# A change to a kernel

A Trainium2 kernel in raw Bass. Each change is traced through the code before it is run; then its result is given, and at the end why.

## The inputs

From the reference program:

~~~python
D_MODEL = 1024
BATCH = 1
SEQ = 256
DEPTH = 2
N_MIXERS = 2
N_CONV = (DEPTH + 1) // 2
N_ATTN = DEPTH // 2
CONV_WIDTH = 31
N_HEADS = 8
HEAD_DIM = D_MODEL // (2 * N_HEADS)
V_DIM = 2 * HEAD_DIM
Q_BLOCK = 128
NUM_BUCKETS = 32
MAX_EXACT = NUM_BUCKETS // 2
MAX_DISTANCE = 128
D_FF = int(math.ceil(8 * D_MODEL / 3 / 256) * 256)
PLE_DIM = 256
EPS = 1e-6
DEPTH_2 = 1
CHUNK = 64
SGU_BLOCK = 128
D_A = 1024
A_GROUPS = 8
A_GROUP_DIM = D_A // A_GROUPS
D_B = 1024
POOL_WINDOWS = (2, 4, 8, 16)
B_GROUPS = len(POOL_WINDOWS)
B_GROUP_DIM = D_B // B_GROUPS
D_C = 1024
CONV_WIDTH_2 = 3
N_BRANCH = 3
SPLIT_SIZES = (D_A, D_A, D_A, D_B, D_B, D_C, D_C, D_C, D_C, N_BRANCH * D_MODEL)
N_IN = sum(SPLIT_SIZES)
SPLIT_OFFSETS = tuple(int(o) for o in np.cumsum(SPLIT_SIZES)[:-1])
RMS_EPS = 1e-6
LN_EPS = 1e-5
_drawn_inputs = setup_inputs
def setup_inputs(seed=0):
    out = dict(first_inputs(seed))
    for name, value in second_inputs(seed + 1).items():
        if name != "x":
            out[name + "_2"] = value
    return out
def setup_inputs(seed=0):
    import zlib
    import numpy as np
    out = dict(_drawn_inputs(seed))
    spreads = {}
    factors = {'conv_b_pw1': 3.064,
     'conv_ln_b': 3.394,
     'attn_q_norm_g': 2.681,
     'attn_k_norm_g': 2.743,
     'attn_lambda_k2': 4.135,
     'ple_norm_g': 5.14,
     'sgu_ln_g_2': 8.0,
     'sgu_ln_b_2': 48.807,
     'sgu_b_2': 8.0,
     'pool_b_2': 8.0,
     'pool_scale_2': 3.62,
     'conv_b_2': 50.073,
     'attn_lambda_k1': 2.856}
    for name, (base, spread) in spreads.items():
        noise = np.random.default_rng([zlib.crc32(name.encode()), seed]).standard_normal(out[name].shape)
        drawn = base * np.exp(spread * noise) if base else spread * noise
        out[name] = __import__('jax').numpy.asarray(drawn.astype(out[name].dtype))
    for name, factor in factors.items():
        out[name] = (out[name] * factor).astype(out[name].dtype)
    return out
~~~

## The kernel

This version passes the check below. Parts that the changes do not touch are left out, as marked.

~~~python
import math
from contextlib import ExitStack
import numpy as np
import concourse.bass as bass
from concourse import mybir
F32 = mybir.dt.float32
F32R = mybir.dt.float32r
I32 = mybir.dt.int32
ALU = mybir.AluOpType
ACT = mybir.ActivationFunctionType
AX = mybir.AxisListType.X
P = 128
SEQ, D = 256, 1024
TT = SEQ // P
KB = D // P
DFF = 2816
PLE = 256
TAPS = 31
# ... lines 19 to 21 left out
EPS = 1e-6
# ... lines 23 to 28 left out
GU = DFF // 256
# ... lines 30 to 33 left out
G, NPIECE = {}, 0
for _name, _n in STREAM:
    G[_name] = NPIECE
# ... lines 37 to 42 left out
for _name, _n in [("conv_g", 8), ("b_a", 8), ("b_g", 8), ("dw_b", 8), ("ln_g", 8), ("ln_b", 8), ("ffn_g0", 8),
                  ("ffn_g1", 8), ("ple_g0", 8), ("ple_g1", 8), ("attn_g", 8), ("norm_g2", 8), ("c3_w", 24),
                  ("c3_b", 8), ("q_g", 1), ("k_g", 1), ("sub_g", 1), ("sgu_b", 8), ("dw_w", 8 * TAPS)]:
    PCOL[_name] = PCOLS
    PCOLS += _n
CONV_PE = 5
# ... lines 49 to 55 stand in the diff
    ctx = ExitStack()
    with ctx:
        def sb(name, shape, dt=F32):
            return ctx.enter_context(nc.sbuf_tensor(name, shape, dt))
        def sem(name):
            return ctx.enter_context(nc.semaphore(name))
# ... lines 62 to 65 left out
        x_hi = sb("x_hi", [P, KB, SEQ], F32R)
        x_lo = sb("x_lo", [P, KB, SEQ], F32R)
        z_hi = sb("z_hi", [P, KB, SEQ], F32R)
        z_lo = sb("z_lo", [P, KB, SEQ], F32R)
# ... lines 70 to 72 left out
        st = sb("st", [P, 96])
        st2 = sb("st2", [P, 64])
# ... lines 75 to 81 left out
        banks = [ctx.enter_context(nc.psum_tensor(f"bank{b}", [P, 512], F32)) for b in range(8)]
        def view(off, *dims):
            n = int(np.prod(dims))
            assert off + n <= NA
            v = arena[:, off:off + n]
            if len(dims) == 1:
                return v
            names = "abc"[:len(dims)]
            return v.rearrange(f"p ({' '.join(names)}) -> p {' '.join(names)}",
                               **{c: d for c, d in zip(names, dims)})
# ... lines 92 to 95 left out
        y_odd = view(9968, 2, SEQ)
# ... lines 97 to 99 left out
        sq_x = view(6384, TT, D)
        row_b2 = view(8432, D)
        p_t0 = view(9456, 2, SEQ)
        sig = view(10480, 2, SEQ)
# ... lines 104 to 110 stand in the diff
        prod_t = view(3072, 2, 512)
        junk = view(4096, D)
        wt = view(1024, 2, 384)
        sq_o = view(1792, 2, P)
# ... lines 115 to 154 left out
        dve_step, pool_step = sem("dve_step"), sem("pool_step")
        ev = {}
        def S(name):
            if name not in ev:
                ev[name] = sem(name)
# ... lines 160 to 166 stand in the diff
            return prm[:, PCOL[name] + i:PCOL[name] + i + n]
        filled = {}
        jobs = {}
        job_no = {}
        block = ctx.enter_context(nc.Block())
        @block.sync
        def _(sp):
# ... lines 174 to 183 left out
        def bcast(src, i, n=1):
# ... lines 185 to 187 left out
        def _(pe):
# ... lines 189 to 194 left out
            def end(key, b, ins, piece=None, release=None):
                if release is None:
                    frees[b] += 1
                    release = (bank_free[b], frees[b])
                if piece is None:
                    ins.then_inc(pe_filled, 1)
                    count["filled"] += 1
                    filled[key] = (pe_filled, count["filled"], b, release)
                else:
                    ins.then_inc(w_used, 1)
                    filled[key] = (w_used, piece + 1, b, release)
                released[b] = release
            def mm3(dst, s_hi, s_lo, m_hi, m_lo, first, last):
                pe.matmul(dst, s_hi, m_hi, start=first, stop=False)
                pe.matmul(dst, s_hi, m_lo, start=False, stop=False)
                return pe.matmul(dst, s_lo, m_hi, start=False, stop=last)
            def tok(ap, k, t):
                return ap[:, k, t * P:(t + 1) * P]
            def wait_job(*keys):
                for key in keys:
# ... lines 215 to 226 stand in the diff
                            c = slice(k * 512, (k + 1) * 512)
                            ins = mm3(banks[b][:, :], tok(a_hi, 4 * a + k, t), tok(a_lo, 4 * a + k, t),
                                      w_hi[:, s, c], w_lo[:, s, c], a == 0 and k == 0, a == 1 and k == 3)
                        if a == 1:
                            end((key, t), b, ins, g0 + 1 if t == 1 else None, release(t) if release else None)
                        elif t == 1:
                            ins.then_inc(w_used, 1)
                        for step in hooks.get((a, t), ()):
                            step()
                    if a == 0 and between:
                        between()
            def transpose_job(key, src, wait, gain):
                pe.wait_ge(*wait)
                n = job_no[key] = len(job_no)
                b = 2 + n % 2
# ... lines 242 to 261 stand in the diff
                lo_ready(pe, g)
                for t in range(TT):
                    for n in range(2):
# ... lines 265 to 273 left out
            def feature_piece(key, g, b, release=None, ready=None):
                lo_ready(pe, g)
                begin(b)
                for c in range(2):
                    for k in range(KB):
                        if ready and c == 0 and k % 4 == 0:
                            ready(k // 4)
                        w = slice(k * 256 + c * P, k * 256 + (c + 1) * P)
                        ins = mm3(banks[b][:, c * SEQ:(c + 1) * SEQ], w_hi[:, g % SPLIT, w], w_lo[:, g % SPLIT, w],
# ... lines 283 to 289 stand in the diff
                    n = job_no[("hid", layer, i)] = len(job_no)
                    b = 2 + n % 2
                    begin(b)
                    for t in range(TT):
                        pe.wait_ge(S("hidden"), 2 * (GU * layer + i) + t + 1)
# ... lines 295 to 299 left out
                def down(q):
                    for a in range(2 if q < 5 else 1):
                        i = 2 * q + a
                        g = g0 + (down_at(q) + a if q < 5 else 32)
                        wait_job(("hid", layer, i))
                        lo_ready(pe, g)
# ... lines 306 to 311 stand in the diff
                                    c = slice(k * D + n * 512, k * D + (n + 1) * 512)
                                    zk = (2 * i + k) % KB
                                    ins = mm3(banks[b][:, :], tok(z_hi, zk, t), tok(z_lo, zk, t),
                                              w_hi[:, g % SPLIT, c], w_lo[:, g % SPLIT, c],
                                              i == 0 and k == 0, i == GU - 1 and k == 1)
# ... lines 317 to 323 left out
                for i in range(GU):
                    token_chunk(("gu", layer, i), g0 + gu_at(i), x_hi, x_lo, ready=ready_from(m) if i == 0 else None,
                                release=lambda t: (S("hidden"), 2 * (GU * layer + i) + t + 1),
                                between=(lambda: hidden_job(i - 1)) if i else None,
                                hooks=later(m, 1) if i == 0 else {})
# ... lines 329 to 339 stand in the diff
                    pe.transpose(banks[b][:, 0:P], ident[:, :], ident[:, :])
            def keep_busy(times, b):
                begin(b)
                for _ in range(times):
                    pe.matmul(banks[b][:, 0:P], ones[:, :], ident[:, :], start=True, stop=True)
# ... lines 345 to 353 left out
            def pw1(f):
                q = PW_AT[f]
                feature_piece(("pw1", f), G["pw1"] + q, (0, 1, 4, 7)[q % 4], (S("u"), q + 1),
                              ready=(lambda n: wait_job(("x", n, 0), ("x", n, 1))) if q == 0 else None)
# ... lines 358 to 370 left out
            def mean_of(f, first=False, last=False):
                if first:
                    begin(0)
                if f < CONV_PE:
                    pe.wait_ge(S("conv"), f + 1)
# ... lines 376 to 397 left out
            for f in range(KB):
                pe.wait_ge(S("y_sq"), f // 2 + 1)
                ins = pe.matmul(banks[7][:, 0:SEQ], inv_d, sq[:, f, :], start=f == 0, stop=f == KB - 1)
# ... lines 401 to 410 stand in the diff
                def go():
                    j, b0 = hd % 4, 4 + 2 * (hd % 2)
                    for c in range(2):
# ... lines 414 to 458 left out
            token_chunk(("q", 1), g + 4, x_hi, x_lo,
                        hooks={(0, 1): [qk_jobs(0, 0)], (1, 0): [qk_jobs(0, 1)], (1, 1): [group_logits(0), logits(1)]})
            token_chunk(("k", 1), g + 6, x_hi, x_lo,
                        hooks={(0, 0): [logits(2)], (0, 1): [weights(0)], (1, 0): [logits(3)]})
            token_chunk(("v", 0), g + 8, x_hi, x_lo, release=lambda t: (S("v_copied"), t + 1),
                        hooks={(0, 0): [weights(1)], (0, 1): [qk_jobs(1, 0)], (1, 0): [weights(2)]})
            token_chunk(("v", 1), g + 10, x_hi, x_lo, release=lambda t: (S("v_copied"), t + 3),
                        hooks={(0, 0): [qk_jobs(1, 1)], (0, 1): [group_logits(4), logits(5)],
                               (1, 0): [weights(3), logits(6)], (1, 1): [weights(4), logits(7)]})
            for step in (values(0), weights(5), values(1), weights(6), values(2), weights(7), values(3)):
                step()
            def o_jobs(n):
# ... lines 471 to 480 stand in the diff
                for n in range(2):
                    token_chunk((name, n), G[name] + 2 * n, x_hi, x_lo,
                                ready=ready_from(5) if name == "av" and n == 0 else None,
                                hooks=later(5, 1) if name == "av" and n == 0 else {})
# ... lines 485 to 490 left out
            pe.wait_ge(S("sgu_masked"), 1)
            pe.wait_ge(S("sgu_ready"), 2)
            for t in range(TT):
                for q in range(2):
# ... lines 495 to 500 left out
                    end(("mixed", t, q), b, ins)
            token_chunk(("az", 1), G["az"] + 2, x_hi, x_lo)
            def y_jobs(name, src, n):
                def go():
                    for t in range(TT):
# ... lines 506 to 513 stand in the diff
            for n in range(2):
                token_chunk(("wa", n), G["wa"] + 2 * n, z_hi, z_lo, ready=job_ready("ya") if n == 0 else None,
                            hooks={(0, 0): [y_jobs("ya", au, 1)]} if n == 0 else {})
            for n in range(2):
                token_chunk(("bp", n), G["bp"] + 2 * n, x_hi, x_lo)
# ... lines 519 to 523 left out
            for f in range(KB):
# ... lines 525 to 528 left out
                dst = banks[b][:, (f % 2) * SEQ:(f % 2 + 1) * SEQ]
# ... lines 530 to 552 left out
            for n in range(2):
                token_chunk(("wb", n), G["wb"] + 2 * n, z_hi, z_lo, ready=job_ready("yb") if n == 0 else None,
                            hooks={(0, 0): [y_jobs("yb", au, 1)]} if n == 0 else {})
            for j in range(KB):
                for a in range(2):
                    feature_piece(("cc", j, a), G["cc"] + 2 * j + a, 4 + (2 * j + a) % 4,
# ... lines 559 to 565 stand in the diff
            for n in range(2):
                token_chunk(("wout", n), G["wout"] + 2 * n, x_hi, x_lo, ready=job_ready("merged") if n == 0 else None,
                            hooks={(0, 0): [y_jobs("merged", merged, 1)]} if n == 0 else {},
                            release=h_release(6, n))
        def take(eng, key):
            s, v, b, _ = filled[key]
            eng.wait_ge(s, v)
            return banks[b], bank_free[b]
        def freed(eng, key):
            eng.wait_ge(*filled[key][3])
        @block.gpsimd
        def _(pool):
            n = [0]
            def link(ins):
                n[0] += 1
                ins.then_inc(pool_step, 1)
                pool.wait_ge(pool_step, n[0])
# ... lines 583 to 587 left out
            pool.memset(u_pad[:, :, 0:TAPS - 1], 0.0).then_inc(S("consts"), 1)
# ... lines 589 to 591 left out
            pool.dma_start(lam_t[:, :, :], bass.AP(lam_rows.tensor, 0, [[0, P], [HD, 4], [1, HD]])).then_inc(S("ld_lam"), 16)
            pool.wait_ge(S("x_ss"), 2)
            link(pool.tensor_scalar(st2[:, 60:62], st[:, 80:82], 1.0 / D, EPS, ALU.mult, ALU.add))
            pool.tensor_tensor(st2[:, 48:50], st2[:, 60:62], st2[:, 56:58], ALU.pow).then_inc(S("x_r"), 1)
# ... lines 596 to 622 stand in the diff
            pool.dma_start(pool_row, bcast(rows, 3, 2)).then_inc(S("ld_pool"), 16)
            for t in range(TT):
                for q in range(2):
                    freed(pool, ("mixed", t, q))
            pool.dma_start(final_row, bcast(rows, 5)).then_inc(S("ld_final"), 16)
            for t in range(TT):
                pool.wait_ge(S("h_ss"), 27 + t)
                link(pool.tensor_tensor(st[:, 8 + t:9 + t], st[:, t:t + 1], st[:, 2 + t:3 + t], ALU.add))
                link(pool.tensor_scalar(st2[:, 58 + t:59 + t], st[:, 8 + t:9 + t], 1.0 / D, EPS, ALU.mult, ALU.add))
                pool.tensor_tensor(st2[:, 12 + t:13 + t], st2[:, 58 + t:59 + t], st2[:, 56:57], ALU.pow).then_inc(S("out_r"), 1)
        @block.scalar
        def _(act):
            fed = [0]
            def feed(to):
                while fed[0] <= min(to, NPIECE - 1):
                    g = fed[0]
                    act.wait_ge(raw_loaded[g % RAW], 16 * (g // RAW + 1))
                    if g >= SPLIT:
                        act.wait_ge(w_used, g - SPLIT + 1)
                    act.activation(w_hi[:, g % SPLIT, :], raw[:, g % RAW, :], ACT.Copy).then_inc(hi_done, 1)
                    fed[0] += 1
            def ahead(g):
                feed(g + SPLIT - 1)
            tables = [0]
            def table(func):
# ... lines 648 to 657 stand in the diff
            def h_stats(m, n):
                for t in range(TT):
                    act.wait_ge(S("h_done"), 4 * m + 2 * n + t + 1)
                    if 4 * m + 2 * n >= 2:
                        act.wait_ge(S("h_ss"), 4 * m + 2 * n + t - 1)
                    act.activation((junk if m < 6 else junk_f)[:, t * 512:(t + 1) * 512], h[:, t, n * 512:(n + 1) * 512],
                                   ACT.Square, accum_out=st[:, 4 * (m % 2) + 2 * n + t:4 * (m % 2) + 2 * n + t + 1]) \
                       .then_inc(S("h_ss"), 1)
            def plain_hi(key, dst, k0, w):
                bank, _ = take(act, ("tr",) + key)
                src = bank[:, :].rearrange("p (k c) -> p k c", k=4)
                act.activation(dst[:, k0:k0 + 4, w], src, ACT.Copy).then_inc(S("t_hi"), 1)
            def ffn(layer, m):
                g0 = G[f"ffn{layer}"]
                def hidden_hi(i):
                    bank, _ = take(act, ("tr", "hid", layer, i))
                    k0 = (2 * i) % KB
                    act.activation(z_hi[:, k0:k0 + 2, :], bank[:, :].rearrange("p (k s) -> p k s", k=2),
                                   ACT.Copy).then_inc(S("t_hi"), 1)
                for i in range(GU):
# ... lines 678 to 682 left out
                    else:
                        act.wait_ge(S("r_done"), m + 1)
                    for t in range(TT):
                        bank, _ = take(act, (("gu", layer, i), t))
                        if i:
                            act.wait_ge(S("hidden"), 2 * (GU * layer + i - 1) + t + 1)
                        act.activation(silu_t[:, t, :], bank[:, 0:256], ACT.Silu,
                                       scale=st2[:, 2 * m + t:2 * m + t + 1]).then_inc(S("silu"), 1)
# ... lines 691 to 703 left out
            def ple(layer, m):
                g0 = G[f"ple{layer}"]
                for n in range(2):
# ... lines 707 to 711 left out
                    for t in range(TT):
                        bank, free = take(act, (("ple", layer, n), t))
                        if n == 0 and t == 0:
                            act.wait_ge(S("r_done"), m + 1)
                        if n:
                            act.wait_ge(S("gate_used"), 4 * layer + t + 1)
                        act.activation(gate_t[:, t, :], bank[:, :], ACT.Sigmoid,
                                       scale=st2[:, 2 * m + t:2 * m + t + 1]).then_inc(free, 1)
                h_stats(m + 1, 1)
                h_split(m + 1, 1)
            def p_split(layer):
                act.wait_ge(S(f"ld_p{layer}"), 16)
                act.activation(z_hi[:, KB - 2:KB, :], p_t1[:, :, :] if layer else p_t0, ACT.Copy).then_inc(S("p_hi"), 1)
            def proj_copy(layer):
                for t in range(TT):
                    for n in range(2):
                        bank, free = take(act, ("proj", layer, t, n))
                        act.activation(pp[:, t, n * 512:(n + 1) * 512], bank[:, :], ACT.Copy).then_inc(free, 1)
# ... lines 730 to 736 left out
            act.activation(x_s[:, 0, :], h[:, 0, :], ACT.Copy, scale=st2[:, 48:49]).then_inc(S("x_scaled"), 1)
# ... lines 738 to 743 left out
            def sigmoid(f):
                q = PW_AT[f]
                bank, _ = take(act, ("pw1", f))
# ... lines 747 to 762 left out
            def conv_out(f):
                bank, _ = take(act, ("conv", f))
# ... lines 765 to 873 left out
            def o_hi(n):
                for t in range(TT):
                    bank, _ = take(act, ("tr", "o", n, t))
# ... lines 877 to 966 left out
            for n in range(2):
                if n:
                    for w in range(4):
                        bank, _ = take(act, ("pool", w))
# ... lines 971 to 980 left out
            for n in range(2):
# ... lines 982 to 986 left out
                for t in range(TT):
                    bank, free = take(act, (("gb", n), t))
                    freed(act, (("wa", n), t))
                    act.activation(gate[:, t, n * 512:(n + 1) * 512], bank[:, :], ACT.Sigmoid,
                                   scale=st2[:, 10 + t:11 + t]).then_inc(free, 1)
# ... lines 992 to 995 left out
            for j in range(KB):
# ... lines 997 to 1002 left out
                act.activation(c_h[:, s, :], bank[:, 0:SEQ], ACT.Copy).then_inc(S("c_hc"), 1)
# ... lines 1004 to 1007 left out
                act.activation(z_hi[:, j, :], c_f[:, s, :], ACT.Copy).then_inc(S("yc_hi"), 1)
            for n in range(2):
                ahead(G["gc"] + 2 * n + 1)
                for t in range(TT):
                    bank, free = take(act, (("gc", n), t))
                    freed(act, (("wb", n), t))
                    act.activation(gate[:, t, n * 512:(n + 1) * 512], bank[:, :], ACT.Sigmoid,
                                   scale=st2[:, 10 + t:11 + t]).then_inc(free, 1)
# ... lines 1016 to 1026 left out
            act.activation(av[:, 0, :], av[:, 0, :], ACT.Copy, scale=st2[:, 12:13]).then_inc(S("out_ready_0"), 1)
        @block.vector
        def _(dve):
            fed = [0]
            n = [0]
            def link(ins):
                n[0] += 1
                ins.then_inc(dve_step, 1)
                dve.wait_ge(dve_step, n[0])
            def feed(to):
                while fed[0] <= min(to, NPIECE - 1):
                    g = fed[0]
                    fed[0] += 1
                    if g in POOL_LO:
                        continue
                    dve.wait_ge(hi_done, g + 1)
                    dve.tensor_tensor(w_lo[:, g % SPLIT, :], raw[:, g % RAW, :], w_hi[:, g % SPLIT, :].bitcast(F32),
                                      ALU.subtract).then_inc(lo_done, 1)
            def ahead(g):
                feed(g + SPLIT - 1)
            def rsqrt(src, v, yy, tmp, scale, eps, done, fill={}):
                if not isinstance(src, list):
                    src, v, yy, tmp = [src], [v], [yy], [tmp]
                ts, tt, stt = dve.tensor_scalar, dve.tensor_tensor, dve.scalar_tensor_tensor
                steps = [lambda i: ts(v[i], src[i], scale, eps, ALU.mult, ALU.add),
                         lambda i: ts(yy[i].bitcast(I32), v[i].bitcast(I32), 1, None, ALU.logical_shift_right),
                         lambda i: ts(yy[i].bitcast(I32), yy[i].bitcast(I32), -1.0, float(0x5F3759DF), ALU.mult, ALU.add)]
                steps += [lambda i: tt(tmp[i], yy[i], yy[i], ALU.mult),
                          lambda i: stt(out=tmp[i], in0=v[i], scalar=-0.5, in1=tmp[i], op0=ALU.mult, op1=ALU.mult),
                          lambda i: stt(out=yy[i], in0=tmp[i], scalar=1.5, in1=yy[i], op0=ALU.add, op1=ALU.mult)] * 3
                at = [0] * len(src)
                for j, step in enumerate(steps):
                    for i in range(len(src)):
                        if j:
                            dve.wait_ge(dve_step, at[i])
                        ins = step(i)
                        if j == len(steps) - 1 and i == len(src) - 1:
                            ins.then_inc(done, 1)
                        else:
                            n[0] += 1
                            at[i] = n[0]
                            ins.then_inc(dve_step, 1)
                    if j in fill:
                        fill[j]()
# ... lines 1071 to 1108 stand in the diff
                dve.wait_ge(S("t_hi"), hi_count[0])
                dve.tensor_tensor(lo[:, k0:k0 + 4, w], bank[:, :].rearrange("p (k c) -> p k c", k=4),
                                  hi[:, k0:k0 + 4, w].bitcast(F32), ALU.subtract).then_inc(free, 1)
            def ffn(layer, m, gname):
                g0 = G[f"ffn{layer}"]
                def hidden_lo(i):
                    bank, free = take(dve, ("tr", "hid", layer, i))
                    k0 = (2 * i) % KB
                    hi_count[0] += 1
                    dve.wait_ge(S("t_hi"), hi_count[0])
                    dve.tensor_tensor(z_lo[:, k0:k0 + 2, :], bank[:, :].rearrange("p (k s) -> p k s", k=2),
                                      z_hi[:, k0:k0 + 2, :].bitcast(F32), ALU.subtract).then_inc(free, 1)
                dve.wait_ge(S("r_done"), m + 1)
                for i in range(GU):
# ... lines 1123 to 1127 left out
                    for t in range(TT):
                        bank, free = take(dve, (("gu", layer, i), t))
                        dve.wait_ge(S("silu"), 2 * (GU * layer + i) + t + 1)
# ... lines 1131 to 1135 left out
                    if i >= 2 and i % 2 == 0:
                        ahead(g0 + down_at(i // 2 - 1))
                        ahead(g0 + down_at(i // 2 - 1) + 1)
                hidden_lo(GU - 1)
                ahead(g0 + 32)
# ... lines 1141 to 1149 stand in the diff
                dve.tensor_tensor(hs, hs, bank[:, :], ALU.add).then_inc(S("h_done"), 1)
            def ple(layer, m, gname):
                g0 = G[f"ple{layer}"]
                for n in range(2):
# ... lines 1154 to 1157 left out
                    for t in range(TT):
                        freed(dve, (("ple", layer, n), t))
                        c = slice(n * 512, (n + 1) * 512)
                        dve.tensor_tensor(prod_t[:, t, :], gate_t[:, t, :], pp[:, t, c], ALU.mult).then_inc(S("gate_used"), 1)
                        dve.wait_ge(S("gate_used"), 4 * layer + 2 * n + t + 1)
# ... lines 1163 to 1169 stand in the diff
                                  ALU.subtract).then_inc(S("p_split"), 1)
            dve.wait_ge(S("ld_par"), 16)
            dve.wait_ge(S("x_ss"), 2)
            dve.wait_ge(S("x_r"), 1)
            dve.tensor_scalar(x_s[:, 1, :], h[:, 1, :], st2[:, 49:50], None, ALU.mult).then_inc(S("x_scaled_1"), 1)
# ... lines 1175 to 1185 left out
            def gated(f):
                q = PW_AT[f]
                bank, free = take(dve, ("pw1", f))
                dve.wait_ge(S("sig"), q + 1)
                dve.scalar_tensor_tensor(out=u_pad[:, f, TAPS - 1:], in0=bank[:, 0:SEQ], scalar=col("b_a", f),
                                         in1=sig[:, q % 2, :], op0=ALU.add, op1=ALU.mult).then_inc(S("u"), 1)
# ... lines 1192 to 1200 stand in the diff
                    c, shifted, w = tap % 2, u_pad[:, f, tap:tap + SEQ], col("dw_w", f * TAPS + tap)
                    if tap == 0:
                        ins = dve.tensor_scalar(sums[0], shifted, w, col("dw_b", f), ALU.mult, ALU.add)
                    elif tap == 1:
# ... lines 1205 to 1227 stand in the diff
            dve.wait_ge(S("conv"), CONV_PE)
            for i in range(4):
                k = slice(2 * i, 2 * i + 2)
                dve.tensor_tensor(y[:, k, :], y[:, k, :], bank[:, 0:SEQ].unsqueeze(1).to_broadcast([P, 2, SEQ]),
# ... lines 1232 to 1242 left out
            def v_split(i):
# ... lines 1244 to 1246 left out
                dve.tensor_tensor(z_lo[:, k, :], v_f[:, k, :], z_hi[:, k, :].bitcast(F32), ALU.subtract) \
                   .then_inc(S("v_split"), 1)
# ... lines 1249 to 1257 left out
            dve.wait_ge(S("h_biased"), 2)
            for t in range(TT):
                add_h((("pw2", 0), t), 0, t)
            ahead(G["pw2"] + 2)
            h_split(0, 0, "ffn_g0")
            ahead(G["pw2"] + 3)
# ... lines 1264 to 1270 stand in the diff
            dve.tensor_reduce(st[:, 88:90], lam_t[:, 0:4:2, :], AX, ALU.add).then_inc(S("lam_sum"), 1)
            dve.tensor_scalar(st[:, 92:93], col("q_g"), HD ** -0.5, None, ALU.mult).then_inc(S("attn_small"), 1)
            dve.tensor_scalar(st[:, 93:94], col("k_g"), 1.0, None, ALU.mult).then_inc(S("attn_small"), 1)
            dve.tensor_scalar(st[:, 95:96], col("sub_g"), 1.0 - LAMBDA_INIT, None, ALU.mult).then_inc(S("attn_small"), 1)
# ... lines 1275 to 1296 left out
            def masked(hd):
# ... lines 1298 to 1300 left out
                for c in range(2):
                    bank, _ = take(dve, ("lg", hd, c))
# ... lines 1303 to 1306 left out
            def mix(hd):
# ... lines 1308 to 1316 left out
                dve.scalar_tensor_tensor(out=wt[:, p, SEQ:384], in0=v[:, 2 * SEQ + P:768],
                                         scalar=st2[:, 52 + 2 * p:53 + 2 * p], in1=v[:, 2 * SEQ:2 * SEQ + P],
                                         op0=ALU.mult, op1=ALU.add).then_inc(S("w_mix"), 1)
            def o_evac(pair):
                bank, free = take(dve, ("pv", pair))
                dve.tensor_tensor(oo[:, :, 2 * pair * P:(2 * pair + 2) * P].rearrange("p t (h d) -> p t h d", h=2),
                                  bank[:, :].rearrange("p (t h d) -> p t h d", t=TT, h=2),
                                  rec[:, 2 * pair:2 * pair + 2, 0:4:2].rearrange("p h t -> p t h").unsqueeze(3)
                                  .to_broadcast([P, TT, 2, P]), ALU.mult).then_inc(free, 1)
            def o_norm(n_):
# ... lines 1327 to 1330 left out
                for t in range(TT):
                    v = oo[:, t, n_ * 512:(n_ + 1) * 512].rearrange("p (g d) -> p g d", d=P)
                    f = st2[:, 16 + 8 * n_ + 4 * t:20 + 8 * n_ + 4 * t]
                    dve.tensor_tensor(v, v, f.unsqueeze(2).to_broadcast([P, 4, P]), ALU.mult).then_inc(S("o_normed"), 1)
            def o_split(n_):
                for t in range(TT):
                    bank, free = take(dve, ("tr", "o", n_, t))
                    hi_count[0] += 1
                    dve.wait_ge(S("t_hi"), hi_count[0])
# ... lines 1340 to 1383 left out
            for t in range(TT):
                add_h((("wo", 0), t), 0, t)
            ahead(G["wo"] + 2)
            h_split(3, 0, "ffn_g1")
# ... lines 1388 to 1394 stand in the diff
            for n_ in range(2):
                for t in range(TT):
                    freed(dve, (("av", n_), t))
            link(dve.tensor_tensor(st[:, 20:22], st[:, 16:20:2], st[:, 17:20:2], ALU.add))
            dve.tensor_scalar(st[:, 20:22], st[:, 20:22], -1.0 / D, None, ALU.mult).then_inc(S("v_mean"), 1)
# ... lines 1400 to 1405 left out
            for t in range(TT):
# ... lines 1407 to 1409 left out
                dve.tensor_tensor(av[:, t, :], av[:, t, :], ln_row[:, 1, :], ALU.add).then_inc(S("sgu_ready"), 1)
                if t:
                    ahead(G["au"] + 1)
            for t in range(TT):
                dve.tensor_scalar(diag[:, t, :], ident[:, :], st2[:, 10 + t:11 + t], None, ALU.mult).then_inc(S("diag"), 1)
# ... lines 1415 to 1420 left out
            for n_ in range(2):
                for t in range(TT):
                    bank, free = take(dve, ("mixed", t, n_))
                    freed(dve, (("au", n_), t))
                    for j in range(4):
                        gi = 4 * n_ + j
                        c = slice(gi * P, (gi + 1) * P)
                        ins = dve.scalar_tensor_tensor(out=au[:, t, c], in0=bank[:, j * P:(j + 1) * P],
# ... lines 1429 to 1450 left out
            for w in range(4):
                bank, free = take(dve, ("pool", w))
                hi_count[0] += 1
                dve.wait_ge(S("t_hi"), hi_count[0])
                dve.tensor_tensor(z_lo[:, 2 * w:2 * w + 2, :], bank[:, :].rearrange("p (k s) -> p k s", k=2),
                                  z_hi[:, 2 * w:2 * w + 2, :].bitcast(F32), ALU.subtract).then_inc(free, 1)
# ... lines 1457 to 1459 left out
            for n_ in range(2):
                c = slice(n_ * 512, (n_ + 1) * 512)
                for t in range(TT):
                    bank, free = take(dve, ("pooled", n_, t))
                    dve.tensor_tensor(au[:, t, c], bank[:, :], pool_row[:, 0, c], ALU.add).then_inc(free, 1)
# ... lines 1465 to 1495 left out
            for j in range(KB):
# ... lines 1497 to 1511 left out
                bank, _ = take(dve, ("cc", j, 1))
# ... lines 1513 to 1543 left out
def constants():
# ... lines 1545 to 1548 left out
    for w, win in enumerate(WINDOWS):
        for s in range(SEQ):
            lo = max(0, s - win + 1)
# ... lines 1552 to 1558 left out
def kernel(**inputs):
# ... lines 1560 to 1575 left out
    for l in range(2):
        ws[G[f"proj{l}"]] = rows_cols(a["ple_w_proj"][l], 0, 2, slice(0, D))
        chunks(f"ple{l}", a["ple_w_gate"][l])
        g0 = G[f"ffn{l}"]
        both = np.stack([a["ffn_w_gate"][l].reshape(D, GU, 256), a["ffn_w_up"][l].reshape(D, GU, 256)], 2)             .reshape(D, GU * 512)
# ... lines 1581 to 1595 left out
        for k, (one, two) in enumerate([(5, 7), (6, 8)]):
# ... lines 1597 to 1645 left out
~~~

## The check

Each version is built for the chip and then run in the instruction-level simulator with its race detector on. The run must end, and the outputs must be finite and agree with the reference within bounds. A version can fail by a data race, a semaphore race, a deadlock, NaN or inf, wrong values, a read of memory that it has not written, or a refusal by the build. The simulator fills memory that was never written with NaN and refuses most reads of bytes that still belong to an earlier tile.

## Change 1, to the kernel above

~~~diff
--- before.py
+++ after.py
@@ -49,7 +49,7 @@
 PW_ORDER = (0, 5, 1, 2, 6, 3, 4, 7)
 PW_AT = {f: q for q, f in enumerate(PW_ORDER)}
 DIAGS = 4
-POOL_LO = range(2, 9)
+POOL_LO = [G["ffn0"] + 34, G["ffn1"] + 34]
 PADDED = TAPS - 1 + SEQ
 TAP_GROUPS = [(0, 7), (7, 6), (13, 6), (19, 6), (25, 6)]
 def build(nc, ws, x_tok, p_feat, par, rows, lam_rows, rel, onehot, sgu_w, pool_m, toep, out):
@@ -104,7 +104,6 @@
         wide = view(10992, 3, SEQ)
         y_sum = wide[:, 0, :]
         pp = view(15616, TT, D)
-        stage = view(0, 2, 512)
         silu_t = view(1024, 2, 256)
         hid = view(1536, 2, 256)
         gate_t = view(2048, 2, 512)
@@ -160,7 +159,7 @@
             return ev[name]
         def lo_ready(eng, g):
             if g in POOL_LO:
-                eng.wait_ge(S("lo_pool"), g - POOL_LO[0] + 1)
+                eng.wait_ge(S("lo_pool"), POOL_LO.index(g) + 1)
             else:
                 eng.wait_ge(lo_done, g + 1 - len([p for p in POOL_LO if p < g]))
         def col(name, i=0, n=1):
@@ -215,12 +214,12 @@
                     pe.wait_ge(*jobs[key])
             def token_chunk(key, g0, a_hi, a_lo, ready=None, between=None, release=None, hooks={}):
                 for a in range(2):
-                    if ready:
-                        ready(a)
                     lo_ready(pe, g0 + a)
                     s = (g0 + a) % SPLIT
                     for t in range(TT):
                         b = t
+                        if ready:
+                            ready(a, t)
                         if a == 0:
                             begin(b)
                         for k in range(4):
@@ -242,20 +241,20 @@
                 begin(b)
                 for k in range(4):
                     ins = pe.transpose(banks[b][:, k * P:(k + 1) * P], src[:, k * P:(k + 1) * P], ident[:, :])
-                end(("tr",) + key, b, ins)
                 if gain:
                     count["gain"] += 1
                     jobs[key] = (S("x_split"), count["gain"])
-                else:
+                end(("tr",) + key, b, ins, release=jobs.get(key))
+                if not gain:
                     jobs[key] = released[b]
             def h_release(m, n):
                 return lambda t: (S("h_done"), 4 * m + 2 * n + t + 1)
-            def h_jobs(m, n):
-                for t in range(TT):
-                    transpose_job((m, n, t), h[:, t, n * 512:(n + 1) * 512], (S("h_done"), 4 * m + 2 * n + t + 1), True)
+            def h_job(m, n, t):
+                return lambda: transpose_job((m, n, t), h[:, t, n * 512:(n + 1) * 512],
+                                             (S("h_done"), 4 * m + 2 * n + t + 1), True)
             def ready_from(m):
-                def ready(a):
-                    wait_job((m, a, 0), (m, a, 1))
+                def ready(a, t):
+                    wait_job((m, a, t))
                 return ready
             def projection(layer, g, bank, between=None):
                 pe.wait_ge(S("p_split"), layer + 1)
@@ -283,7 +282,7 @@
                                   x_hi[:, k, :], x_lo[:, k, :], k == 0, k == KB - 1)
                 end(key, b, ins, g, release)
             def later(m, n):
-                return {(0, 0): [lambda: h_jobs(m, n)]}
+                return {(0, 0): [h_job(m, n, 0)], (0, 1): [h_job(m, n, 1)]}
             def ffn(layer, m):
                 g0 = G[f"ffn{layer}"]
                 def hidden_job(i):
@@ -306,6 +305,8 @@
                         for n in range(2):
                             for t in range(TT):
                                 b = 4 + 2 * n + t
+                                if i == GU - 1 and n == 1:
+                                    h_job(m + 1, 0, t)()
                                 if i == 0:
                                     begin(b)
                                 for k in range(2):
@@ -329,11 +330,11 @@
                     if i >= 2 and i % 2 == 0:
                         down(i // 2 - 1)
                 down(5)
-                h_jobs(m + 1, 0)
             def ple(layer, m):
                 g0 = G[f"ple{layer}"]
                 token_chunk(("ple", layer, 0), g0, x_hi, x_lo, ready=ready_from(m), hooks=later(m, 1))
-                token_chunk(("ple", layer, 1), g0 + 2, x_hi, x_lo, between=lambda: h_jobs(m + 1, 0))
+                token_chunk(("ple", layer, 1), g0 + 2, x_hi, x_lo, between=h_job(m + 1, 0, 0),
+                            hooks={(1, 0): [h_job(m + 1, 0, 1)]})
             def keep_warm(times, b):
                 begin(b)
                 for _ in range(times):
@@ -401,10 +402,11 @@
             end("var", 7, ins, release=(S("y_r"), 1))
             projection(0, G["proj0"], (1, 4, 5, 6))
             keep_warm(32, 7)
-            def z_ready(a):
+            def z_ready(a, t):
                 pe.wait_ge(S("v_split"), 2 * a + 2)
             token_chunk(("pw2", 0), G["pw2"], z_hi, z_lo, ready=z_ready, release=h_release(0, 0))
-            token_chunk(("pw2", 1), G["pw2"] + 2, z_hi, z_lo, between=lambda: h_jobs(0, 0), release=h_release(0, 1))
+            token_chunk(("pw2", 1), G["pw2"] + 2, z_hi, z_lo, between=h_job(0, 0, 0),
+                        hooks={(1, 0): [h_job(0, 0, 1)]}, release=h_release(0, 1))
             ffn(0, 0)
             ple(0, 1)
             def logits(hd):
@@ -471,10 +473,11 @@
                 for t in range(TT):
                     transpose_job(("o", n, t), oo[:, t, n * 512:(n + 1) * 512], (S("o_normed"), 2 * n + t + 1), False)
             projection(1, G["proj1"], (4, 5, 6, 7), between=lambda: o_jobs(0))
-            def o_ready(a):
-                wait_job(("o", a, 0), ("o", a, 1))
+            def o_ready(a, t):
+                wait_job(("o", a, t))
             token_chunk(("wo", 0), G["wo"], z_hi, z_lo, ready=o_ready, hooks={(0, 0): [lambda: o_jobs(1)]}, release=h_release(3, 0))
-            token_chunk(("wo", 1), G["wo"] + 2, z_hi, z_lo, between=lambda: h_jobs(3, 0), release=h_release(3, 1))
+            token_chunk(("wo", 1), G["wo"] + 2, z_hi, z_lo, between=h_job(3, 0, 0),
+                        hooks={(1, 0): [h_job(3, 0, 1)]}, release=h_release(3, 1))
             ffn(1, 3)
             ple(1, 4)
             for name in ("av", "au"):
@@ -506,8 +509,8 @@
                         transpose_job((name, n, t), src[:, t, n * 512:(n + 1) * 512], (S(name), 2 * n + t + 1), False)
                 return go
             def job_ready(name):
-                def ready(a):
-                    wait_job((name, a, 0), (name, a, 1))
+                def ready(a, t):
+                    wait_job((name, a, t))
                 return ready
             token_chunk(("ga", 0), G["ga"], x_hi, x_lo)
             token_chunk(("ga", 1), G["ga"] + 2, x_hi, x_lo, between=y_jobs("ya", au, 0))
@@ -559,7 +562,7 @@
                                   (S("c_zr"), j + 1) if a else None)
             for n in range(2):
                 token_chunk(("gc", n), G["gc"] + 2 * n, x_hi, x_lo)
-            def c_ready(a):
+            def c_ready(a, t):
                 pe.wait_ge(S("yc_split"), 4 * a + 4)
             token_chunk(("wc", 0), G["wc"], z_hi, z_lo, ready=c_ready)
             token_chunk(("wc", 1), G["wc"] + 2, z_hi, z_lo, between=y_jobs("merged", merged, 0))
@@ -596,27 +599,42 @@
             pool.wait_ge(S("x_scaled"), 1)
             pool.wait_ge(S("x_scaled_1"), 1)
             pool.dma_start(row_b2, bcast(rows, 0)).then_inc(S("ld_b2"), 16)
-            for g in POOL_LO:
+            pool.wait_ge(S("ld_b2"), 16)
+            pool.wait_ge(S("v_split"), 4)
+            for n_ in range(2):
+                for t in range(TT):
+                    c = slice(n_ * 512, (n_ + 1) * 512)
+                    pool.tensor_tensor(h[:, t, c], h[:, t, c], row_b2[:, c], ALU.add).then_inc(S("h_biased"), 1)
+            def factor(m):
+                c = 4 * (m % 2)
+                pool.wait_ge(S("h_ss"), 4 * m + 4)
+                link(pool.tensor_tensor(st[:, 8:10], st[:, c:c + 2], st[:, c + 2:c + 4], ALU.add))
+                link(pool.tensor_scalar(st2[:, 60:62], st[:, 8:10], 1.0 / D, EPS, ALU.mult, ALU.add))
+                pool.tensor_tensor(st2[:, 2 * m:2 * m + 2], st2[:, 60:62], st2[:, 56:58], ALU.pow).then_inc(S("r_done"), 1)
+            def low(g):
                 pool.wait_ge(hi_done, g + 1)
                 pool.tensor_tensor(w_lo[:, g % SPLIT, :], raw[:, g % RAW, :], w_hi[:, g % SPLIT, :].bitcast(F32),
                                    ALU.subtract).then_inc(S("lo_pool"), 1)
-            pool.wait_ge(S("ld_b2"), 16)
-            pool.wait_ge(S("v_split"), 4)
-            for n_ in range(2):
-                for t in range(TT):
-                    c = slice(n_ * 512, (n_ + 1) * 512)
-                    pool.tensor_tensor(h[:, t, c], h[:, t, c], row_b2[:, c], ALU.add).then_inc(S("h_biased"), 1)
-            pool.wait_ge(S("h_done"), 4)
+            factor(0)
             pool.wait_ge(S("toep_out"), 16)
             pool.dma_start(toep_t[:, :, 0:SEQ], bass.AP(toep.tensor, P - 1, [[383, P], [P * 384, HEADS], [1, SEQ]])) \
                 .then_inc(S("ld_toep"), 16)
             pool.dma_start(toep_t[:, :, SEQ:384], bass.AP(toep.tensor, 2 * P - 1, [[383, P], [P * 384, HEADS], [1, P]])) \
                 .then_inc(S("ld_toep"), 16)
+            low(POOL_LO[0])
+            factor(1)
+            factor(2)
+            factor(3)
+            pool.wait_ge(S("r_done"), 4)
             pool.wait_ge(S("h_done"), 16)
             pool.dma_start(ln_row, bcast(rows, 1, 2)).then_inc(S("ld_sgu"), 16)
             pool.dma_start(sgu_t, sgu_w).then_inc(S("ld_sgu"), 16)
             pool.wait_ge(S("ld_sgu"), 32)
             pool.memset(sgu_t[HD:P, :, 0:HD], 0.0).then_inc(S("sgu_masked"), 1)
+            pool.wait_ge(S("sgu_masked"), 1)
+            low(POOL_LO[1])
+            factor(4)
+            factor(5)
             pool.wait_ge(S("h_done"), 24)
             pool.dma_start(pm, pool_m).then_inc(S("ld_pm"), 16)
             pool.wait_ge(S("sgu_ready"), 2)
@@ -648,10 +666,12 @@
                 c = 10 + tables[0]
                 tables[0] += 1
                 act.activation(st[:, c:c + 1], ident[:, 0:1], func)
+            gains = [0]
             def split_hi(key, dst, k0, w):
-                freed(act, ("tr",) + key)
-                src = stage[:, job_no[key] % 2, :].rearrange("p (k c) -> p k c", k=4)
-                act.activation(dst[:, k0:k0 + 4, w], src, ACT.Copy).then_inc(S("t_hi"), 1)
+                bank, _ = take(act, ("tr",) + key)
+                gains[0] += 1
+                act.wait_ge(S("gained"), gains[0])
+                act.activation(dst[:, k0:k0 + 4, w], bank[:, :].rearrange("p (k c) -> p k c", k=4), ACT.Copy).then_inc(S("t_hi"), 1)
             def h_split(m, n):
                 for t in range(TT):
                     split_hi((m, n, t), x_hi, 4 * n, slice(t * P, (t + 1) * P))
@@ -1071,38 +1091,24 @@
                 if len(src) > 1:
                     dve.wait_ge(dve_step, n[0])
             hi_count = [0]
-            stage_read = [0, 0]
-            split_count = [0]
             def gain_block(key, gain):
-                bank, free = take(dve, ("tr",) + key)
-                s = job_no[key] % 2
-                if stage_read[s]:
-                    dve.wait_ge(S("x_split"), stage_read[s])
-                dve.tensor_tensor(stage[:, s, :].rearrange("p (k c) -> p k c", k=4),
-                                  bank[:, :].rearrange("p (k c) -> p k c", k=4),
-                                  gain.unsqueeze(2).to_broadcast([P, 4, P]), ALU.mult).then_inc(free, 1)
+                bank, _ = take(dve, ("tr",) + key)
+                v = bank[:, :].rearrange("p (k c) -> p k c", k=4)
+                dve.tensor_tensor(v, v, gain.unsqueeze(2).to_broadcast([P, 4, P]), ALU.mult).then_inc(S("gained"), 1)
+            gains_read = [0]
             def split_lo(key, hi, lo, k0, w):
-                s = job_no[key] % 2
+                bank, _ = take(dve, ("tr",) + key)
                 hi_count[0] += 1
-                split_count[0] += 1
-                stage_read[s] = split_count[0]
+                gains_read[0] += 1
+                dve.wait_ge(S("gained"), gains_read[0])
                 dve.wait_ge(S("t_hi"), hi_count[0])
-                dve.tensor_tensor(lo[:, k0:k0 + 4, w], stage[:, s, :].rearrange("p (k c) -> p k c", k=4),
+                dve.tensor_tensor(lo[:, k0:k0 + 4, w], bank[:, :].rearrange("p (k c) -> p k c", k=4),
                                   hi[:, k0:k0 + 4, w].bitcast(F32), ALU.subtract).then_inc(S("x_split"), 1)
             def h_split(m, n, gname):
                 for t in range(TT):
                     gain_block((m, n, t), col(gname, 4 * n, 4))
                 for t in range(TT):
                     split_lo((m, n, t), x_hi, x_lo, 4 * n, slice(t * P, (t + 1) * P))
-            def h_factor(m, fill={}):
-                dve.wait_ge(S("h_ss"), 4 * m + 4)
-                c = 4 * (m % 2)
-                link(dve.tensor_tensor(st[:, 8:10], st[:, c:c + 2], st[:, c + 2:c + 4], ALU.add))
-                c = slice(2 * m, 2 * m + 2)
-                rsqrt(st[:, 8:10], st2[:, 60:62], st2[:, c], st2[:, 62:64], 1.0 / D, EPS, S("r_done"),
-                      fill)
-            def h_split_factor(m, gname):
-                h_factor(m, {9: lambda: h_split(m, 1, gname)})
             def plain_lo(key, hi, lo, k0, w):
                 bank, free = take(dve, ("tr",) + key)
                 hi_count[0] += 1
@@ -1141,9 +1147,7 @@
                 for n in range(2):
                     for t in range(TT):
                         add_h(("ffn", layer, n, t), n, t)
-                    if n == 0:
-                        h_split(m + 1, 0, gname)
-                h_split_factor(m + 1, gname)
+                    h_split(m + 1, n, gname)
             def add_h(key, n, t):
                 bank, free = take(dve, key)
                 hs = h[:, t, n * 512:(n + 1) * 512]
@@ -1163,7 +1167,6 @@
                         dve.tensor_tensor(h[:, t, c], h[:, t, c], prod_t[:, t, :], ALU.add).then_inc(S("h_done"), 1)
                 h_split(m + 1, 1, gname)
                 feed(g0 + 6)
-                h_factor(m + 1)
             def p_split(layer):
                 dve.wait_ge(S("p_hi"), layer + 1)
                 dve.tensor_tensor(z_lo[:, KB - 2:KB, :], p_t1[:, :, :] if layer else p_t0, z_hi[:, KB - 2:KB, :].bitcast(F32),
@@ -1192,9 +1195,7 @@
             def taps_on_vector(f, side):
                 last = [0, 0]
                 dve.wait_ge(S("u"), PW_AT[f] + 1)
-                if f:
-                    dve.wait_ge(S("conv"), f)
-                sums = (banks[6][:, 0:SEQ], banks[6][:, SEQ:2 * SEQ])
+                sums = (y[:, f, :], y_odd[:, f % 2, :])
                 for tap in range(TAPS):
                     if tap in side:
                         side[tap]()
@@ -1205,23 +1206,24 @@
                         ins = dve.tensor_scalar(sums[1], shifted, w, None, ALU.mult)
                     else:
                         dve.wait_ge(dve_step, last[c])
-                        ins = dve.scalar_tensor_tensor(out=y_odd[:, f % 2, :] if tap == TAPS - 2 else sums[c], in0=shifted, scalar=w, in1=sums[c],
+                        ins = dve.scalar_tensor_tensor(out=sums[c], in0=shifted, scalar=w, in1=sums[c],
                                                        op0=ALU.mult, op1=ALU.add)
                     n[0] += 1
                     ins.then_inc(dve_step, 1)
                     last[c] = n[0]
                 dve.wait_ge(dve_step, n[0])
-                dve.tensor_tensor(y[:, f, :], sums[0], y_odd[:, f % 2, :], ALU.add).then_inc(S("conv"), 1)
+                dve.tensor_tensor(sums[0], sums[0], sums[1], ALU.add).then_inc(S("conv"), 1)
             bank, free = take(dve, "bias")
             dve.tensor_copy(bias_row[:, 0:SEQ], bank[0:HEADS, 0:SEQ]).then_inc(free, 1)
             freed(dve, "bias")
             dve.tensor_scalar(bias_row[:, 0:1], bias_row[:, 0:1], 1.0, None, ALU.mult).then_inc(S("bias_row"), 1)
             dve.memset(bias_row[:, SEQ:384], NEG).then_inc(S("bias_row"), 1)
             gated(0)
-            taps_on_vector(0, {8: lambda: gated(5), 21: lambda: gated(1), 23: lambda: p_split(0)})
-            taps_on_vector(1, {2: lambda: gated(2)})
-            taps_on_vector(2, {0: lambda: gated(6), 10: lambda: gated(3)})
-            taps_on_vector(3, {0: lambda: gated(4), 26: lambda: gated(7)})
+            taps_on_vector(0, {2: lambda: feed(3), 6: lambda: gated(5), 9: lambda: feed(4), 12: lambda: gated(1),
+                               14: lambda: p_split(0), 17: lambda: feed(5)})
+            taps_on_vector(1, {0: lambda: gated(2), 8: lambda: feed(6)})
+            taps_on_vector(2, {0: lambda: gated(6), 4: lambda: feed(7), 12: lambda: gated(3)})
+            taps_on_vector(3, {0: lambda: gated(4), 8: lambda: feed(8), 26: lambda: gated(7)})
             taps_on_vector(4, {})
             bank, free = take(dve, "mean")
             dve.wait_ge(S("conv_pe"), KB - CONV_PE)
@@ -1264,7 +1266,7 @@
             dve.wait_ge(S("h_biased"), 4)
             for t in range(TT):
                 add_h((("pw2", 1), t), 1, t)
-            h_split_factor(0, "ffn_g0")
+            h_split(0, 1, "ffn_g0")
             ffn(0, 0, "ple_g0")
             dve.wait_ge(S("ld_lam"), 16)
             link(dve.tensor_tensor(lam_t[:, 0:4:2, :], lam_t[:, 0:4:2, :], lam_t[:, 1:4:2, :], ALU.mult))
@@ -1388,7 +1390,7 @@
             ahead(G["wo"] + 3)
             for t in range(TT):
                 add_h((("wo", 1), t), 1, t)
-            h_split_factor(3, "ffn_g1")
+            h_split(3, 1, "ffn_g1")
             ffn(1, 3, "ple_g1")
             ple(1, 4, "norm_g2")
             ahead(G["av"] + 3)
~~~

### Trace

1. Hunks in order.
 - `POOL_LO` becomes `[G["ffn0"] + 34, G["ffn1"] + 34]`, and `lo_ready` indexes that list.
 - The arena view `stage` (words 0 to 1023) goes.
 - `token_chunk` calls `ready(a, t)` inside the t loop, after `lo_ready`.
 - `transpose_job` passes `release=jobs.get(key)`, so gain jobs free banks 2 and 3 by `x_split`.
 - `h_jobs` becomes `h_job` per t, with new hooks in `later`, ffn, ple, pw2 and wo.
 - Pool loses eight-wide low work, gains `factor(0..5)` and `low` twice; `h_factor` leaves Vector.
 - Scalar's `split_hi` and Vector's `gain_block` and `split_lo` work on the bank in place, with a new semaphore `gained`.
 - The conv taps sum in `y[:, f, :]` and `y_odd[:, f % 2, :]` instead of bank 6. The wait on `conv` goes, and `feed(3)` to `feed(8)` enter as side work.

2. Low-part bookkeeping. For a g outside the list, `g + 1 - len([p for p in POOL_LO if p < g])` is the number of Vector increments through g, because `feed` skips the same g. For the two pool pieces, `POOL_LO.index(g) + 1` gives 1 and 2, and pool runs `low(POOL_LO[0])` then `low(POOL_LO[1])`. Before reading, `low` waits `hi_done` for g + 1. That Scalar write itself waited `w_used`, so the `w_lo` slot is free. The raw reload lines are left out. The counts agree.

3. Does the in-place gain order its accesses? `gain_block` takes the bank after `pe_filled`, reads v and writes v, then increments `gained`. One tensor input is PSUM, the other SBUF, and the output is 4 bytes wide, so the PSUM page's write rule and its limit of one PSUM input hold. `split_hi` waits `gained` for its own count. `split_lo` waits `gained` and `t_hi`, reads the bank, and increments `x_split`. PE rewrites the bank only after the release, which is `x_split` at this job's count. The jobs of t = 0 and t = 1 take banks 2 and 3, one each: Scalar reads one while Vector gains the other, which are different banks. On one bank the chain is PE, Vector, Scalar, Vector, PE, each link a semaphore.

4. Do the counts match? PE assigns `count["gain"]` 1, 2, ... in issue order: (m,0,0), (m,0,1), (m,1,0), (m,1,1). Vector's printed `h_split` goes t = 0, 1 for each n, and Scalar's `h_split` likewise. `bank_free` is bumped in `frees` only when release is None; gain jobs no longer bump it, and Vector no longer increments it there. For a plain job, `jobs.get(key)` is None, so `end` takes the default and `jobs[key] = released[b]` follows. The x jobs' Vector and Scalar lines are partly left out.

5. Can Vector's "gain both, then split both" lock with the separated PE jobs? Vector cannot split t = 0 until PE has issued t = 1, so PE must not wait in between on anything behind that split.
 - pw2: between the two jobs, PE does `lo_ready` for pw2 + 3 and the a = 1, t = 0 matmuls. Vector's preceding `ahead(G["pw2"] + 2)` is `feed(G["pw2"] + 2 + SPLIT - 1)`, which covers pw2 + 3 for SPLIT of two or more. wo has the same shape in its visible lines.
 - `down(5)`: only the n = 1, t = 0 matmuls stand between, with `begin` skipped since i is 10. h_done 4(m+1)+1 and +2 come from n = 0 adds whose ends precede.
 - `later`: between (m,1,0) and (m,1,1) PE runs `ready(0, 1)`, waiting on (m,0,1), which Vector split before the n = 1 work.
 - ple: the a = 1 piece g0 + 3 must be fed before Vector's `h_split(m+1, 0)`. Those Vector lines and SPLIT are left out, so this rests partly on unseen text. The visible remainder shows no cycle.

6. Does splitting the wait by t lose data? With a = 0, t = 0 the matmuls read columns of token tile 0 in x_hi and x_lo, k 0 to 3, exactly what job (m,0,0) fills. For a = 1, t = 1 the job is (m,1,1). `z_ready` and `c_ready` ignore t and keep the full wait. Each operand has its wait.

7. Pool's factors. `factor(m)` waits `h_ss` 4m + 4, and `link` orders the sum and the affine before pow. st2[:, 56:58] is already the exponent for x_r. Scalar's next write of the same st columns is h_stats(m + 2); the visible ffn and ple code waits `r_done` before getting there. For m = 2, `factor(2)` precedes `factor(3)` in pool order, and Scalar waits `r_done` 4 in ffn(1,3). The columns st2[:, 60:62] are reused on the same partitions, hence the same Q7 core, behind the linked sum of the next factor.
 Who on Vector reads the factors now? `ffn` keeps `wait_ge(S("r_done"), m + 1)`. The `diag` loop reads st2[:, 10:12] after `freed` on av. Scalar's av lines are left out, so that transitive path is plausible but not printed.

8. Can pool's order lock? After `factor(0)` it issues toep, then waits hi_done for ffn0 + 35 in `low`, then h_ss 8. GU is 11: 22 gate/up pieces and 11 down pieces make 33, consistent with `g0 + 32` as the last. Piece +34 then looks like the second ple piece, if ple follows in STREAM. Its high part needs only w_used of ffn pieces, not `r_done` 2, with several slots. The second `low` sits before `factor(4)` the same way. Toep formerly waited h_done 4; h_ss 4 comes later, since Scalar's h_stats(0,1) waited h_done 4.

9. Conv sums. Tap 0 writes `y[:, f, :]`, tap 1 `y_odd`, and later taps wait `last[c]`. The final add waits n[0], covering both last taps. The reuse question: f = 0's add reads y_odd[0], f = 2's tap 1 writes it, and no wait on `conv` remains. All are Vector instructions, and the PSUM page says the Vector queue is strict FIFO. Between stand 31 taps of f = 1, with waits on dve_step of instructions issued after that add, and each Vector operation starts after the previous pipe drains. This is write-after-read, not the stale read-after-write of the Vector page. PE's `mean_of` still waits `conv` f + 1 before reading y[f]. Placement of y is left out; tap 0 already waits `u`.

10. Side feeds. Tap 2 of f = 0 feeds pieces through 3, tap 9 piece 4, tap 17 piece 5; f = 1 feeds 6, f = 2 feeds 7, f = 3 feeds 8. If pw1 starts the stream, gated(1) is q = 2 and needs piece 2, fed no later than tap 2; gated(2) is q = 3, also fed; gated(6), q = 4, was fed at tap 9; gated(3), q = 5, at tap 17; gated(4), q = 6, in f = 1; gated(7), q = 7, in f = 2. Every low part precedes its consumer on Vector. The high parts need w_used a few pieces back, which PE reaches with `u` counts already given.

11. Weighing. The riskiest new access is Vector's in-place write of banks 2 and 3 with Scalar reading behind it; `act.wait_ge(S("gained"), gains[0])` and the `x_split` release close it. The residual risks are the dropped `conv` wait over y_odd and deadlock in the ple feed lines that are left out. No printed line leads to a failure, so the forecast is a pass.

Verdict before the run: it passes the check (chance of passing: 76 in 100).

### Result

The version passed the check. It also gave the right result on a Trainium2 chip.

## Why change 1 passed

A near version failed with a data race:

~~~text
RaceCondition: Serialization hazard (Pool instruction with Q7 core 4 writing SBUF partitions 64-79 then Pool instruction with Q7 core 0 writing SBUF partitions 64-79): the earlier instruction is Pool instruction #36 and engine Pool is only synchronized with Pool instructions through #35 when the current instruction issues; two Q7 cores both reading, or both writing, the same 16 SBUF partitions at the same time can corrupt data and hang the Pool engine (seen on trn2 hardware). Make the Pool engine wait for the earlier instruction's completion before it issues the current one.
Earlier instruction:
[cut]
~~~

From that version to this one:

~~~diff
--- before.py
+++ after.py
@@ -626,4 +626,5 @@
             factor(2)
             factor(3)
+            pool.wait_ge(S("r_done"), 4)
             pool.wait_ge(S("h_done"), 16)
             pool.dma_start(ln_row, bcast(rows, 1, 2)).then_inc(S("ld_sgu"), 16)
@@ -631,4 +632,5 @@
             pool.wait_ge(S("ld_sgu"), 32)
             pool.memset(sgu_t[HD:P, :, 0:HD], 0.0).then_inc(S("sgu_masked"), 1)
+            pool.wait_ge(S("sgu_masked"), 1)
             low(POOL_LO[1])
             factor(4)
~~~

HD is `D_MODEL // (2 * N_HEADS)` = 64, so `pool.memset(sgu_t[HD:P, :, 0:HD], 0.0)` starts at partition 64. Pool counts its cores from the operand's start, so core 0 writes partitions 64-79. The neighbours the change adds, the pow of `factor(3)` and the subtract of `low(POOL_LO[1])`, start at partition 0, and there core 4 owns 64-79.

The GPSIMD page says consecutive Pool instructions are no barrier between cores.

The near version had no such waits. Its message, core 4 writing and then core 0, with instruction #36 unsynchronised, fits that pow and then the memset: the memset is the only printed Pool compute that starts at partition 64, and the pow is the last Pool compute before it. The pow has no `link`, and `h_done` 16 precedes it, because `factor(3)` waits `h_ss` 16. Here `pool.wait_ge(S("r_done"), 4)` waits for that pow. `pool.wait_ge(S("sgu_masked"), 1)` closes the mirror pair, memset then `low`; without it alone: not run.

In the starting kernel the last Pool compute before the memset was the `h_biased` adds, already covered by `h_done`. The next Pool compute after it came behind `freed` of "mixed", whose matmuls waited `sgu_masked`.

The trace in hindsight. The forecast was right, but no step examined the memset at partition 64 or the two added waits; step 7 discussed cores only for `st2`. Step 1's "eight-wide low work" is false: `range(2, 9)` is seven pieces. Step 9's "each Vector operation starts after the previous pipe drains" is too broad: the Vector page says a next operation that is not held starts earlier. The `dve_step` waits across f = 1 order the `y_odd` reuse anyway.

Steps 2, 3, 4, 5, 7, 8, 9 and 10 rested partly on left-out lines, among them the raw reload, SPLIT, the ple feeds, STREAM, Scalar's av lines and the placement of y. In the simulator, the pass settles the ple deadlock doubt and the `y_odd` race.

To carry over. When work is moved onto Pool, check each Pool instruction whose operand starts at a nonzero partition against its new Pool neighbours, before and after, for a completion wait where different cores touch the same 16 partitions.
